# A change to a kernel

A Trainium2 kernel in Tile. Each change is traced through the code before it is run; then its result is given, and at the end why.

## The inputs

From the reference program:

~~~python
D_MODEL = 1024
BATCH = 1
SEQ = 512
DEPTH = 1
N_META = 16
SSM_WIDTH = D_MODEL // 2
SSM_GROUP = 16
SSM_GROUPS = SSM_WIDTH // SSM_GROUP
SSM_STATE = 64
MLSTM_WIDTH = D_MODEL // 2
MLSTM_HEADS = 4
MLSTM_HEAD_DIM = MLSTM_WIDTH // MLSTM_HEADS
MLSTM_CHUNK = 64
QK_CONV = 4
FFN_DIM = 2816
FFN_CONV = 3
NORM_EPS = 1e-6
PAD_LOG_INPUT_GATE = -1e4
IN_WIDTHS = (SSM_WIDTH, MLSTM_WIDTH, MLSTM_WIDTH, MLSTM_WIDTH, MLSTM_WIDTH, MLSTM_HEADS, MLSTM_HEADS, D_MODEL, D_MODEL)
IN_SPLITS = tuple(int(s) for s in np.cumsum(IN_WIDTHS)[:-1])
N_IN = int(sum(IN_WIDTHS))
HEAD_DIM = 64
N_HEADS = D_MODEL // HEAD_DIM
N_MOBA = N_HEADS // 4
N_FOX = (N_HEADS - N_MOBA) // 2
N_DIL = N_HEADS - N_MOBA - N_FOX
N_ALIBI = N_MOBA + N_DIL
MOBA_BLOCK = 256
MOBA_TOPK = 3
MOBA_QCHUNK = 32
FOX_QBLOCK = 128
DIL_PAIRS = ((128, 1), (512, 4), (2048, 16))
DIL_BLOCK = 128
D_FF = 4 * D_MODEL
QKV_COLS = 3 * D_MODEL
FOX_GATE_COLS = N_FOX * HEAD_DIM
W_MOBA = N_MOBA * HEAD_DIM
EPS = 1e-6
def setup_inputs(seed=0):
    out = dict(first_inputs(seed))
    for name, value in second_inputs(seed + 1).items():
        if name != "x":
            out[name + "_2"] = value
    return out
def setup_inputs(seed=0):
    import zlib
    import numpy as np
    out = dict(_drawn_inputs(seed))
    spreads = {}
    factors = {'g_mix_post': 3.292,
     'ssm_lambda_re': 8.0,
     'b_qk_conv': 4.444,
     'g_head_norm': 3.896,
     'g_ffn_pre': 3.214,
     'g_ffn_post': 4.757,
     'b_ffn_conv': 4.746,
     'attn_norm_2': 5.109,
     'b_forget_2': 3.489,
     'q_gain_2': 8.0,
     'k_gain_2': 8.0,
     'out_gain_2': 6.346,
     'mlp_norm_2': 4.356}
    for name, (base, spread) in spreads.items():
        noise = np.random.default_rng([zlib.crc32(name.encode()), seed]).standard_normal(out[name].shape)
        drawn = base * np.exp(spread * noise) if base else spread * noise
        out[name] = __import__('jax').numpy.asarray(drawn.astype(out[name].dtype))
    for name, factor in factors.items():
        out[name] = (out[name] * factor).astype(out[name].dtype)
    return out
~~~

## The kernel

This version passes the check below. Parts that the changes do not touch are left out, as marked.

~~~python
import math
from contextlib import ExitStack
import numpy as np
import concourse.bass as bass
import concourse.tile as tile
from concourse import mybir
from concourse._compat import with_exitstack
F = mybir.dt.float32
R = mybir.dt.float32r
I32 = mybir.dt.int32
AF = mybir.ActivationFunctionType
OP = mybir.AluOpType
PSUM = bass.MemoryType.PSUM
D = 1024
L = 528
S = 512
HF = 258
EPS = 1e-6
NEG = -1e30
G, NP, GH, NCH = 32, 64, 16, 66
VEC = {}
_n = 0
# ... lines 23 to 30 left out
NVEC = _n
# ... lines 32 to 37 left out
    def cols(a):
        a = a.reshape(-1)
        return a.reshape(-1, 128).T
    vec = np.zeros((128, NVEC), f4)
    def put(name, a):
        b, e = VEC[name]
        vec[: a.shape[0], b : b + a.shape[1]] = a
# ... lines 45 to 67 left out
    def tiles(w):
        k, m = w.shape
        return w.reshape(k // 128, 128, m // 128, 128).transpose(2, 1, 0, 3).reshape(m // 128, 128, k)
# ... lines 71 to 88 left out
    def tok(w):
        return w.reshape(8, 128, 256).transpose(1, 0, 2).reshape(128, 2048)
# ... lines 91 to 107 left out
OUT_SHAPE = (8, 128, S)
class Core:
    def __init__(self, tc, ctx, I, O, dbg=False):
# ... lines 111 to 114 left out
        self.cp = ctx.enter_context(tc.tile_pool(name="const", bufs=1))
        self.wp = ctx.enter_context(tc.tile_pool(name="weights", bufs=2))
        self.xp = ctx.enter_context(tc.tile_pool(name="xn", bufs=1))
        self.sp = ctx.enter_context(tc.tile_pool(name="small", bufs=2))
        self.ones = self.cp.tile([128, 1], F, name="ones")
        nc.vector.memset(self.ones, 1.0)
        self.vec = self.cp.tile([128, NVEC], F, name="vec")
        nc.scalar.dma_start(self.vec, I["vec"])
        warm = self.cp.tile([128, 1], F, name="warm")
        nc.scalar.activation(warm, self.ones, AF.Square)
        self.idn = self.cp.tile([128, 128], F, name="idn")
# ... lines 126 to 128 left out
        self.m4 = self.cp.tile([128, 128], F, name="m4")
        self.mB = self.cp.tile([16, 128], F, name="mB")
# ... lines 131 to 134 left out
        self.xh = self.xp.tile([128, 8, L], R, name="xh")
        self.xl = self.xp.tile([128, 8, L], R, name="xl")
    def dump(self, name, hi, lo=None):
        if not self.dbg or "dbg_" + name not in self.O:
            return
        o = self.O["dbg_" + name]
        self.nc.sync.dma_start(o[0], hi.bitcast(F) if lo is not None else hi)
        if lo is not None:
            self.nc.sync.dma_start(o[1], lo.bitcast(F))
    def v(self, name, c=0, n=1, p=128):
        b = VEC[name][0]
        return self.vec[:p, b + c : b + c + n]
    def split_w(self, src, n, eng=None):
        nc = self.nc
        self.wi += 1
        wp = self.wpx if self.wpx is not None and self.wi % 2 else self.wp
        raw = self.wp.tile([128, 1024], F, name="wr", tag="wr", bufs=3)
        nc.sync.dma_start(raw[:, :n], src)
        hi = wp.tile([128, 1024], R, name="wh", tag="wh", bufs=2)
        nc.scalar.copy(hi[:, :n], raw[:, :n])
        lo = wp.tile([128, 1024], R, name="wl", tag="wl", bufs=2)
        (eng or nc.vector).tensor_sub(lo[:, :n], raw[:, :n], hi[:, :n].bitcast(F))
        return hi.rearrange("p (k m) -> p k m", m=128), lo.rearrange("p (k m) -> p k m", m=128)
    def mm3(self, outs, w, kt, xh, xl, first=True, last=True):
        hi, lo = w
        for k in range(kt):
            for t, (a, x) in enumerate(((hi, xh), (hi, xl), (lo, xh))):
                for p, o in enumerate(outs):
                    self.nc.tensor.matmul(o, a[:, k, :], x(k, p), start=first and k == 0 and t == 0,
                                          stop=last and k == kt - 1 and t == 2)
    def rsqrt(self, v, n, out=None):
        nc, sp = self.nc, self.sp
        i = sp.tile([128, n], I32, name="rs_i", tag=f"rs_i{n}")
        nc.vector.tensor_scalar(i, v.bitcast(I32), 1, None, op0=OP.logical_shift_right)
        nc.vector.tensor_scalar(i, i, -1, 0x5F3759DF, op0=OP.mult, op1=OP.add)
        h = sp.tile([128, n], F, name="rs_h", tag=f"rs_h{n}")
        nc.vector.tensor_scalar_mul(h, v, -0.5)
        y = i.bitcast(F)
        a = sp.tile([128, n], F, name="rs_a", tag=f"rs_a{n}")
        for it in range(3):
# ... lines 175 to 177 left out
            y2 = out if last and out is not None else sp.tile([128, n], F, name="rs_y", tag=f"rs_y{n}")
# ... lines 179 to 181 left out
    def tok_rstd(self, ps, acc, starts, scale=1.0 / D):
        nc, n = self.nc, len(starts)
        for i, a in enumerate(acc):
            self.tok_sum(ps, a, starts, i == 0, i == len(acc) - 1)
        return self.tok_finish(ps, n, scale)
    def tok_sum(self, ps, a, starts, first, last):
        for j, s in enumerate(starts):
            self.nc.tensor.matmul(ps[:, j : j + 1], a[:, s : s + 128], self.ones, start=first and j == 0,
                                  stop=last, skip_group_check=True)
    def tok_finish(self, ps, n, scale=1.0 / D):
        nc = self.nc
        v = self.sp.tile([128, n], F, name="ms", tag=f"ms{n}")
        nc.vector.tensor_scalar(v, ps[:, :n], scale, EPS, op0=OP.mult, op1=OP.add)
        return self.rsqrt(v, n)
    def bcast_cols(self, cols, placed):
        for j, o in placed:
            self.nc.tensor.transpose(o, cols[:, j : j + 1].to_broadcast([128, 128]), self.idn)
    def exp_small(self, x, n):
        nc, sp = self.nc, self.sp
        def t(nm, d=F):
            return sp.tile([128, n], d, name=nm, tag=f"{nm}{n}", bufs=1)
# ... lines 203 to 219 left out
HEADTOK = (14, 270)
def mixer(c):
    nc, tc, I = c.nc, c.tc, c.I
    V, A, P = nc.vector, nc.scalar, nc.gpsimd
    xh, xl = c.xh, c.xl
    with ExitStack() as ctx:
        mp = ctx.enter_context(tc.tile_pool(name="mix", bufs=1))
        pd, pm = c.pd, c.pm
        def dense_ps():
            return pd.tile([128, 2, 512], F, name="d", tag="d")
        def misc():
            return pm.tile([128, 512], F, name="m", tag="m")
        hp = ctx.enter_context(tc.tile_pool(name="heads", bufs=1))
        dr = ctx.enter_context(tc.tile_pool(name="restack", bufs=2, space=bass.MemoryType.DRAM))
        fctx = ctx.enter_context(ExitStack())
        fs = fctx.enter_context(tc.tile_pool(name="front", bufs=1))
        ssm = Ssm(c, hp, fs, misc, dr)
        with tc.tile_pool(name="xin", bufs=7, side="right") as xi:
            xts = []
            for k in range(8):
                xt = xi.tile([128, L], F, name="xt")
# ... lines 241 to 246 left out
            for k in range(8):
                sq = xi.tile([128, L], F, name="sq", tag="sq" if k % 4 else f"acc{k}", bufs=2 if k % 4 else 1)
# ... lines 249 to 254 left out
        rstd = mp.tile([128, L], F, name="rstd")
        rst2 = mp.tile([128, 2, HF], F, name="rst2")
# ... lines 257 to 264 left out
        def proj_full(idx, eng=None):
            w = c.split_w(I["w1"][idx], 1024, eng)
            ps = dense_ps()
            c.mm3([ps[:, 0, :264], ps[:, 1, :264]], w, 8,
                  lambda k, p: xh[:, k, 264 * p : 264 * p + 264], lambda k, p: xl[:, k, 264 * p : 264 * p + 264])
            return ps
        def proj_part(src, n=1024, a=None, b=None):
            w = c.split_w(src, n)
            ps = dense_ps()
            if a is None:
                fa = lambda k, p: xh[:, k, HEADTOK[p] : HEADTOK[p] + HF]
                fb = lambda k, p: xl[:, k, HEADTOK[p] : HEADTOK[p] + HF]
            else:
                fa, fb = (lambda k, p: a[:, k, p]), (lambda k, p: b[:, k, p])
            c.mm3([ps[:, 0, :HF], ps[:, 1, :HF]], w, n // 128, fa, fb)
            return ps
        fs2 = fctx.enter_context(tc.tile_pool(name="front2", bufs=1))
# ... lines 282 to 286 left out
        for m in range(4):
            ps = proj_full(m, P)
            u = fs2.tile([128, 8, NCH], F, name="u", tag="sa", bufs=2)
# ... lines 290 to 309 left out
        bp = bctx.enter_context(tc.tile_pool(name="yb", bufs=1))
        ybh = bp.tile([128, 4, 2, HF], R, name="ybh")
        ybl = bp.tile([128, 4, 2, HF], R, name="ybl")
        cctx = ctx.enter_context(ExitStack())
        ml.cp = cctx.enter_context(tc.tile_pool(name="core", bufs=1))
        ml.consts()
        yctx = ctx.enter_context(ExitStack())
        yp = yctx.enter_context(tc.tile_pool(name="ya", bufs=1, side="right"))
        ya = hp.tile([128, 2, 4, 2, HF], R, name="ya", tag="A17")
        yah, yal = ya[:, 0], ya[:, 1]
        mgh = hp.tile([128, 8, 2, HF], R, name="mgh", tag="B18")
        mgl = [None] * 8
        def glu():
# ... lines 323 to 329 left out
            for m in range(4):
                ps = proj_part(I["wglu"][m], 512, yah, yal)
                sg = yp.tile([128, 2, HF], F, name="sg", tag="sg", bufs=2)
# ... lines 333 to 342 left out
        def merge(m):
            sig = []
            for j in range(2):
                ps = proj_part(I["w1"][20 + 2 * m + j])
                sg = hp.tile([128, 2, HF], F, name=f"sg{j}", tag="sig", bufs=6)
# ... lines 348 to 356 left out
            mgl[m] = hp.tile([128, 2, HF], R, name="mgl", tag="qkv", bufs=8)
# ... lines 358 to 377 left out
        c.x1 = y = c.ctx.enter_context(tc.tile_pool(name="resid", bufs=1, side="right")).tile(
            [128, 8, 2, HF], F, name="x1")
        c.wpx = c.fctx.enter_context(tc.tile_pool(name="fweights", bufs=2, side="right"))
        op = ctx.enter_context(tc.tile_pool(name="merge", bufs=2))
# ... lines 382 to 391 left out
        for m in range(8):
            xr = op.tile([128, 2, HF], F, name="xr", tag="xr", bufs=4)
            for p in range(2):
                nc.sync.dma_start(xr[:, p], I["hT"][m][:, HEADTOK[p] : HEADTOK[p] + HF])
            t = op.tile([128, 2, HF], F, name="pt", tag="pt", bufs=2)
# ... lines 397 to 402 left out
        rr = c.xp.tile([128, 2, HF], F, name="ffn_rstd", tag="rrow")
# ... lines 404 to 411 left out
def weave(gens, side=None, extra=()):
    n = len(gens) - len(extra)
    live, once = list(gens[:n]), list(gens[n:])
    while live or once:
        for g in list(live):
            if next(g, live) is live:
                live.remove(g)
        if side is not None:
            next(side, None)
        if once:
            next(once.pop(0))
class SumSq:
    def __init__(self, c, pool, n, count):
        self.c, self.pool, self.n, self.count, self.k = c, pool, n, count, 0
        self.parts = []
    def add(self, y, a=1):
        c = self.c
        if self.k == 0:
            sq = self.pool.tile([128, self.n], F, name="nacc", tag="nacc", bufs=1)
        else:
            sq = self.pool.tile([128, self.n], F, name="nsq", tag="nsq", bufs=2)
        c.nc.scalar.activation(sq if a == 1 else sq.rearrange("p (a b) -> p a b", a=a), y, AF.Square)
        if self.k in (0, self.count - 1):
            self.parts.append(sq)
        else:
            c.nc.gpsimd.tensor_add(self.parts[0], self.parts[0], sq)
        self.k += 1
class PostNorm(SumSq):
    def __init__(self, c, pool, n, count=8):
        super().__init__(c, pool, n, count)
    def finish(self, ps, outs, scale=1.0 / D):
        c = self.c
        n = self.n
        starts = (0, 128, 256, 384) if n == 512 else (0, 128, 256, 384, 388)
        cols = c.tok_rstd(ps, self.parts, starts, scale)
        if n == 512:
            c.bcast_cols(cols, [(j, outs[0][:, 128 * j : 128 * j + 128]) for j in range(4)])
        else:
            c.bcast_cols(cols, [(0, outs[0][:, 0:128]), (1, outs[0][:, 128:256]), (2, outs[0][:, 256:384])])
            c.bcast_cols(cols, [(j, outs[1][:, s - 256 : s - 128]) for j, s in ((2, 256), (3, 384), (4, 388))])
        return cols
class PreNorm(SumSq):
    def __init__(self, c, pool, n, g):
        super().__init__(c, pool, n, 8)
        self.g = g
    def split(self, k, x):
        c, n = self.c, self.n
        nc = c.nc
        h, l = (t[:, k, :n].rearrange("p (a b) -> p a b", a=2) for t in (c.xh, c.xl))
        nc.scalar.activation(h, x, AF.Copy, scale=c.v(self.g, k))
        nc.vector.scalar_tensor_tensor(l, x, c.v(self.g, k), h.bitcast(F), op0=OP.mult, op1=OP.subtract)
        self.add(x, 2)
    def finish(self, ps, starts):
        return self.c.tok_rstd(ps, self.parts, starts)
class Ssm:
    def __init__(self, c, pool, front, misc, dram):
        self.c, self.ss, self.misc, self.dr = c, front, misc, dram
        self.hp = pool
        ss = front
        self.rb = ss.tile([128, 2, G, GH], F, name="ssm_b", tag="t4", bufs=2)
        self.rc = ss.tile([128, 2, G, GH], F, name="ssm_c")
        self.CA = pool.tile([128, G, 9, GH], F, name="CA", tag="B18")
        self.X = pool.tile([128, NCH, 2, G], F, name="X", tag="A17")
        self.Yi = pool.tile([128, G, NCH], F, name="Yi")
        self.AR = pool.tile([128, 2, G], F, name="AR")
        self.AI = pool.tile([128, 2, G], F, name="AI")
        self.U, self.ws = {}, {}
    def pads(self):
        ss, dram = self.ss, self.dr
        z = ss.tile([GH, 896], F, name="z", tag="t4", bufs=2)
        self.c.nc.vector.memset(z, 0.0)
        self.kd = []
        for i in range(2):
            kd = dram.tile([GH, 1920], F, name="kd", tag=f"kd{i}", bufs=1)
            self.c.nc.scalar.dma_start(kd[:, :896], z)
            self.kd.append(kd)
    def load(self):
        nc, I = self.c.nc, self.c.I
        nc.sync.dma_start(self.rb.rearrange("p a g h -> p a (g h)"), I["ssm"][:, 0:2])
        nc.sync.dma_start(self.rc.rearrange("p a g h -> p a (g h)"), I["ssm"][:, 2:4])
    def t32(self, nm, n=G, dt=F):
        return self.ss.tile([128, n], dt, name=nm, tag=f"sm{n}", bufs=13)
    def coeffs(self):
        c, nc, ss = self.c, self.c.nc, self.ss
        V, A = nc.vector, nc.scalar
# ... lines 497 to 520 left out
        pr = ss.tile([128, 9, G], F, name="pr")
        pi = ss.tile([128, 9, G], F, name="pi")
# ... lines 523 to 526 left out
        for lo, n in ((1, 1), (2, 2), (4, 4)):
# ... lines 528 to 531 left out
            m1 = ss.tile([128, 4, G], F, name="m1", tag="cm", bufs=2)
# ... lines 533 to 535 left out
            m2 = ss.tile([128, 4, G], F, name="m2", tag="cm", bufs=2)
# ... lines 537 to 556 left out
        self.BB1 = ss.tile([128, G, GH], F, name="BB1")
        self.BB2 = ss.tile([128, G, GH], F, name="BB2")
        m3 = ss.tile([128, G, GH], F, name="m3", tag="m34")
        def bc(x):
            return x.unsqueeze(2).to_broadcast([128, G, GH])
# ... lines 562 to 564 left out
        m4 = ss.tile([128, G, GH], F, name="m4", tag="m34")
# ... lines 566 to 570 left out
        self.pis = ss.tile([128, 9, G], F, name="pis")
# ... lines 572 to 576 left out
    def powers(self):
        V = self.c.nc.vector
        t = self.fs2.tile([128, 2, 9, G], F, name="cpow", tag="ws", bufs=2)
        self.prs, self.pin = t[:, 0], t[:, 1]
        for o, x, a in ((self.prs, self.pr, self.c.v("sgn")), (self.pin, self.pi, -1.0)):
            V.tensor_scalar_mul(o.rearrange("p e g -> p (e g)"), x.rearrange("p e g -> p (e g)"), a)
    def table(self, eng, out, tmp, x1, x2, p1, p2, gs, e0, ne):
        n = 8
        shp = [128, n, ne, GH]
        def xb(x):
            return x[:, gs : gs + n].unsqueeze(2).to_broadcast(shp)
        def pb(p):
            return p[:, e0 : e0 + ne, gs : gs + n].rearrange("p e g -> p g e").unsqueeze(3).to_broadcast(shp)
        eng.tensor_tensor(tmp, xb(x2), pb(p2), op=OP.mult)
        eng.tensor_tensor(out, xb(x1), pb(p1), op=OP.mult)
        eng.tensor_tensor(out, out, tmp, op=OP.add)
    def prep(self, m, u, eng):
        c, nc, ss, misc = self.c, self.c.nc, self.ss, self.misc
        V, A, P = nc.vector, nc.scalar, nc.gpsimd
        gs = 8 * m
        U = self.U[m] = self.hp.tile([128, 8, NCH], F, name="U", tag="qkv", bufs=8)
        ud = self.dr.tile([8, 128, NCH], F, name="ud", tag="ud")
        nc.scalar.dma_start(ud.rearrange("r p c -> p r c"), u)
        nc.scalar.dma_start(U.rearrange("p g c -> p (g c)"), ud.rearrange("r (h g) c -> (r h) (g c)", g=8))
        wt = (ss.tile([128, 8, 8, GH], F, name="wt", tag="t4", bufs=2) if eng is V else
              self.fs2.tile([128, 8, 8, GH], F, name="wt", tag="tm", bufs=1))
        tmp = (ss if eng is V else self.fs2).tile([128, 8, 8, GH], F, name="tmp", tag="tt" if eng is V else "kt", bufs=1)
        self.table(eng, wt, tmp, self.BB1, self.BB2, self.pr, self.pis, gs, 0, 8)
        ws = self.fs2.tile([128, 8, 128], F, name="ws", tag="ws", bufs=2)
# ... lines 606 to 612 left out
    def inputs(self, m):
        c, nc, misc = self.c, self.c.nc, self.misc
        A = nc.scalar
# ... lines 616 to 622 left out
            def view(b, e):
                return ps[b:e, : 4 * NCH].rearrange("p (g c) -> p g c", c=NCH)
            def xv(b, e, s):
                return self.X[b:e, :, s, g0 : g0 + 4].rearrange("p c g -> p g c")
# ... lines 627 to 629 left out
    def ctable(self, m):
        tmp = self.ss.tile([128, 8, 9, GH], F, name="tmp", tag="t4", bufs=2)
        self.table(self.c.nc.vector, self.CA[:, 8 * m : 8 * m + 8], tmp, self.rc[:, 0], self.rc[:, 1], self.prs, self.pin,
                   8 * m, 0, 9)
    def kernel(self, m):
        c, nc, ss, misc = self.c, self.c.nc, self.ss, self.misc
        V, A, P = nc.vector, nc.scalar, nc.gpsimd
        gs = 8 * m
        U = self.U[m]
        ca = self.CA[:, gs : gs + 8]
        self.ctable(m)
        kt = self.fs2.tile([GH, 128, 8], F, name="kt", tag="kt", bufs=1)
# ... lines 642 to 648 left out
        dm = self.fs2.tile([GH, GH, 8], F, name="dm")
# ... lines 650 to 654 left out
        tm = self.fs2.tile([128, 128, 8], F, name="tm", tag="tm", bufs=1)
# ... lines 656 to 663 left out
    def recur(self):
        P, X = self.c.nc.gpsimd, self.X
        for k in range(1, NCH - 1):
            a = self.hp.tile([128, 2, G], F, name="ra", tag="ra", bufs=2)
            b = self.hp.tile([128, 2, G], F, name="rb", tag="rb", bufs=2)
            P.tensor_tensor(a, self.AR, X[:, k - 1], op=OP.mult)
            P.tensor_tensor(b, self.AI, X[:, k - 1, ::-1], op=OP.mult)
            P.tensor_tensor(a, a, X[:, k], op=OP.add)
            P.tensor_tensor(X[:, k], a, b, op=OP.add)
    def back(self, yp):
        c, nc, misc = self.c, self.c.nc, self.misc
        V, A = nc.vector, nc.scalar
        yas = yp.tile([128, 4, L], F, name="yas")
        for m in range(4):
            gs = 8 * m
            ys = yp.tile([128, 8, NCH], F, name="ys", tag="ys")
# ... lines 680 to 688 left out
            yt = yp.tile([128, 8, NCH], F, name="yt", tag="yt")
            yd = self.dr.tile([8, 128, NCH], F, name="yd", tag="ud")
# ... lines 691 to 696 left out
class Mlstm:
    TS = (0, 128, 256, 384, 400)
    SS = (0, 128, 256, 384, 512)
    PO = (0, 528, 928, 1200, 1344)
    def __init__(self, c, pool, misc, rstd, proj_full, proj_part, rst2):
        self.c, self.hd, self.misc, self.rstd, self.rst2 = c, pool, misc, rstd, rst2
        self.proj_full, self.proj_part = proj_full, proj_part
        self.ready = {}
    def gates(self, pg):
        c, nc, hd, misc = self.c, self.c.nc, self.hd, self.misc
        V, A, P = nc.vector, nc.scalar, nc.gpsimd
        raw = hd.tile([128, 8, 8], F, name="wgr")
        nc.scalar.dma_start(raw.rearrange("p k m -> p (k m)"), c.I["wg"])
        hi = c.wp.tile([128, 8, 128], R, name="wgh", tag="wh", bufs=2)
# ... lines 711 to 720 left out
        self.f = f = hd.tile([4, L], F, name="f", tag="h2", bufs=3)
        self.li = li = hd.tile([4, L], F, name="li", tag="qkv", bufs=8)
# ... lines 723 to 726 left out
    def rows(self, fs2):
        c, nc, hd, misc = self.c, self.c.nc, self.hd, self.misc
        V, A, P = nc.vector, nc.scalar, nc.gpsimd
        def row(nm):
            return hd.tile([4, L], F, name=nm, tag="h2", bufs=3)
        f, li = (fs2.tile([4, L], F, name=nm, tag="sa", bufs=2) for nm in ("f2", "li2"))
# ... lines 733 to 737 left out
        B = hd.tile([4, L], F, name="B", tag="qkv", bufs=8)
        V.tensor_tensor_scan(B, lf, lf, 0.0, op0=OP.add, op1=OP.bypass)
        V.tensor_sub(li, li, B)
        cm = hd.tile([4, L], F, name="cm")
# ... lines 742 to 752 left out
        self.Ac = hd.tile([128, 5, 4], F, name="Ac")
# ... lines 754 to 756 left out
        self.em = hd.tile([128, 5, 4], F, name="em")
        A.activation(self.em.rearrange("p i h -> p (i h)"), ps[:, 32:52], AF.Exp, scale=-1.0)
    def consts(self):
        c, nc, cp = self.c, self.c.nc, self.cp
        self.Vt = cp.tile([128, 5, 132], F, name="Vt")
        nc.vector.memset(self.Vt[:, :, 128:129], 1.0)
        self.m4, self.mB = c.m4, c.mB
    def conv(self, ps, ch, out):
        c, nc, hd = self.c, self.c.nc, self.hd
        V, A, P = nc.vector, nc.scalar, nc.gpsimd
        cv = hd.tile([128, 3 + L], F, name="cv", tag="h2", bufs=3)
        V.memset(cv[:, :3], 0.0)
        V.tensor_mul(cv[:, 3:].rearrange("p (a b) -> p a b", a=2), ps[:, :, :264],
                     self.rstd.rearrange("p (a b) -> p a b", a=2))
        y = hd.tile([128, L], F, name="cy", tag="h2", bufs=3)
        A.activation(y, cv[:, 3:], AF.Identity, scale=c.v("w_qk", 4 * ch + 3), bias=c.v("b_qk", ch))
        for i in (2, 1, 0):
            V.scalar_tensor_tensor(y, cv[:, i : i + L], c.v("w_qk", 4 * ch + i), y, op0=OP.mult, op1=OP.add)
        A.activation(out, y, AF.Silu)
    def proj(self, h):
        c, nc, hd = self.c, self.c.nc, self.hd
        V, A = nc.vector, nc.scalar
        q = hd.tile([128, L], F, name="q", tag="qkv", bufs=8)
        self.conv(self.proj_full(4 + 4 * h), h, q)
        yield
        k = hd.tile([128, L], F, name="k", tag="qkv", bufs=8)
# ... lines 783 to 785 left out
        v = hd.tile([128, L], F, name="v", tag="qkv", bufs=8)
# ... lines 787 to 790 left out
        sg = hd.tile([128, 2, HF], F, name="so", tag="sig", bufs=6)
# ... lines 792 to 794 left out
    def core(self, h, ybh, ybl):
        c, nc, hd, cp, misc = self.c, self.c.nc, self.hd, self.cp, self.misc
        V, A = nc.vector, nc.scalar
# ... lines 798 to 805 left out
        nb = cp.tile([128, L], F, name="nb", tag="nb", bufs=1)
        nm = cp.tile([128, 640], F, name="nm", tag="nm", bufs=1)
# ... lines 808 to 817 left out
        Pt = cp.tile([128, 1472], F, name="Pt", tag="Pt", bufs=1)
        sc = 128.0 ** -0.5
        for i in range(5):
            s, t0 = self.SS[i], (128 * i if i < 4 else 400)
            n, w = min(128, L - s), L - t0
            d = cp.tile([128, L], F, name="dw", tag="dw", bufs=2)
# ... lines 824 to 843 left out
        msn = hd.tile([128, 5], F, name="msn", tag="c5", bufs=8)
        den = hd.tile([128, 5], F, name="den", tag="c5", bufs=8)
        hb = cp.tile([128, 5, 128], F, name="hb", tag="hb", bufs=1)
# ... lines 847 to 851 left out
        r = hd.tile([128, 5], F, name="rr", tag="c5", bufs=8)
# ... lines 853 to 855 left out
        w2 = hd.tile([128, 5], F, name="w2", tag="c5", bufs=8)
# ... lines 857 to 873 left out
def c_log_sigmoid(c, row, f, n):
    V, A = c.nc.vector, c.nc.scalar
    e, w = row("ls_e"), row("ls_w")
    V.scalar_tensor_tensor(e, f, -1.0, f, op0=OP.mult, op1=OP.min)
    A.activation(e, e, AF.Exp)
    V.tensor_scalar_add(w, e, 1.0)
    V.scalar_tensor_tensor(e, w, -1.0, e, op0=OP.add, op1=OP.subtract)
    A.activation(w, w, AF.Ln)
    V.tensor_sub(w, w, e)
    V.scalar_tensor_tensor(e, f, 0.0, w, op0=OP.min, op1=OP.subtract)
    return e
def res(c, m):
    return c.x1[:, m, :, 2:HF]
def res_update(c, pool, m, y, g, rs, pre):
    V = c.nc.vector
    t = pool.tile([128, S], F, name="ru", tag="ru", bufs=2)
    if g is None:
        V.tensor_add(res(c, m), res(c, m), y.rearrange("p (a b) -> p a b", a=2))
    else:
        V.scalar_tensor_tensor(t, y, c.v(g, m), rs, op0=OP.mult, op1=OP.mult)
        c.nc.gpsimd.tensor_add(res(c, m), res(c, m), t.rearrange("p (a b) -> p a b", a=2))
    if pre is not None:
        pre.split(m, res(c, m))
def ffn(c, rr):
    nc, tc, I = c.nc, c.tc, c.I
    V, A, P = nc.vector, nc.scalar, nc.gpsimd
    xh, xl = c.xh, c.xl
    with ExitStack() as ctx:
        fp = ctx.enter_context(tc.tile_pool(name="ffn", bufs=2))
        pd, pm = c.pd, c.pm
        ah = fp.tile([128, 11, S], R, name="ah", bufs=1)
        al = fp.tile([128, 11, S], R, name="al", bufs=1)
        y = fp.tile([128, 8, S], F, name="fy", bufs=1)
        post = PostNorm(c, fp, S)
        def half(x):
            return lambda k, p: x[:, k, HF * p : HF * p + HF]
        def inner(x):
            return lambda k, p: x[:, k, : 2 * HF].rearrange("p (a b) -> p a b", a=2)[:, :, 2:]
        for ch in range(2):
            for j in range(11):
                f = 11 * ch + j
                w = c.split_w(I["wgu"][f, 0], 1024)
                ps = pd.tile([128, 2, 512], F, name="fg", tag="d")
                c.mm3([ps[:, 0, :HF], ps[:, 1, :HF]], w, 8, half(xh), half(xl))
                gs = fp.tile([128, 2, HF], F, name="gs")
                V.tensor_mul(gs, ps[:, :, :HF], rr)
                a = fp.tile([128, 2, 256], F, name="ga")
# ... lines 921 to 926 left out
                ps = pm.tile([128, 512], F, name="fm", tag="m")
                c.mm3([ps.rearrange("p (a b) -> p a b", a=2)], w, 8, inner(xh), inner(xl))
                t = fp.tile([128, 2, 256], F, name="gt")
# ... lines 930 to 934 left out
            for m in range(8):
                ps = pm.tile([128, 512], F, name="fm", tag="m")
# ... lines 937 to 945 left out
        rs = pm.tile([128, 512], F, name="fm", tag="m")
        post.finish(pm.tile([128, 512], F, name="fm", tag="m"), [rs])
# ... lines 948 to 950 left out
        cols = pre.finish(pm.tile([128, 512], F, name="fm", tag="m"), (0, 128, 256, 384))
        keep_rstd(c, cols, pm.tile([128, 512], F, name="fm", tag="m"))
        c.dump("x1", c.x1[:, :, :, 2:])
def keep_rstd(c, cols, ps):
    V, A = c.nc.vector, c.nc.scalar
    c.rcol = c.cp.tile([128, 4], F, name="rcol")
    c.rcol2 = c.cp.tile([128, 4], F, name="rcol2")
    V.tensor_copy(c.rcol, cols)
    V.tensor_mul(c.rcol2, cols, cols)
    c.rrow = c.xp.tile([128, S], F, name="rrow", tag="rrow")
    c.bcast_cols(cols, [(j, ps[:, 128 * j : 128 * j + 128]) for j in range(4)])
    A.copy(c.rrow, ps)
def attn(c):
    nc, tc, I = c.nc, c.tc, c.I
    V, A, P = nc.vector, nc.scalar, nc.gpsimd
    xh, xl = c.xh, c.xl
    with ExitStack() as ctx:
        ap = ctx.enter_context(tc.tile_pool(name="attn", bufs=2))
        pd = ctx.enter_context(tc.tile_pool(name="apd", bufs=3, space=PSUM))
        po_ = ctx.enter_context(tc.tile_pool(name="apo", bufs=1, space=PSUM))
        pm = ctx.enter_context(tc.tile_pool(name="apm", bufs=2, space=PSUM))
        def dense():
            return pd.tile([128, 512], F, name="ad", tag="ad")
        def scores():
            return pm.tile([128, 512], F, name="as", tag="as", bufs=2)
        def turned():
            return pm.tile([128, 512], F, name="at", tag="at", bufs=2)
        oT = {}
        yh = ap.tile([128, 5, S], R, name="yh", bufs=1)
        yl = ap.tile([128, 5, S], R, name="yl", bufs=1)
        identb = ap.tile([128, 128], mybir.dt.bfloat16, name="identb", bufs=1)
        V.tensor_copy(identb, c.idn)
        maskb = ap.tile([128, 128], mybir.dt.bfloat16, name="maskb", bufs=1)
# ... lines 984 to 986 left out
        qg8 = ap.tile([128, 8], F, name="qg8", bufs=1)
        V.tensor_scalar_mul(qg8, c.v("q_gain", 0, 8), 0.125)
        dr = ctx.enter_context(tc.tile_pool(name="cumrow", bufs=1, space=bass.MemoryType.DRAM))
# ... lines 990 to 1004 left out
        def values(ch):
            pss = [dense(), dense()]
            yield from tokproj(I["wqkv"][ch, 2], pss)
            vv = ap.tile([128, 4, 4, 2, 64], R, name="vv", tag="vv", bufs=2)
            for tt in range(4):
                p = pss[tt // 2][:, 256 * (tt % 2) : 256 * (tt % 2) + 256].rearrange("p (h d) -> p h d", d=64)
                A.activation(vv[:, tt, :, 0], p, AF.Copy, scale=c.rcol[:, tt : tt + 1])
                V.scalar_tensor_tensor(vv[:, tt, :, 1], p, c.rcol[:, tt : tt + 1], vv[:, tt, :, 0].bitcast(F),
                                       op0=OP.mult, op1=OP.subtract)
            vs[ch] = vv
            yield
        def qk(ch, s):
            pss = [dense(), dense()]
            yield from tokproj(I["wqkv"][ch, s], pss)
            ms = c.sp.tile([128, 16], F, name="qms", tag="qms")
            o = ap.tile([128, 4, 256], F, name="qn", tag="qn", bufs=3)
            for b in range(2):
                A.copy(o[:, 2 * b : 2 * b + 2].rearrange("p a b -> p (a b)"), pss[b])
                sq = ap.tile([128, 8, 64], F, name="sq", tag="sq", bufs=1)
                ov = o[:, 2 * b : 2 * b + 2].rearrange("p t (h d) -> p (t h) d", d=64)
                P.tensor_mul(sq, ov, ov)
                V.tensor_reduce(ms[:, 8 * b : 8 * b + 8], sq, axis=mybir.AxisListType.X, op=OP.add)
            w = c.sp.tile([128, 16], F, name="qw", tag="qw")
            V.tensor_mul(w.rearrange("p (t h) -> p t h", h=4), ms.rearrange("p (t h) -> p t h", h=4),
                         c.rcol2.unsqueeze(2).to_broadcast([128, 4, 4]))
            V.tensor_scalar(w, w, 1.0 / 64, EPS, op0=OP.mult, op1=OP.add)
            r = c.rsqrt(w, 16)
            V.tensor_mul(ms.rearrange("p (t h) -> p t h", h=4), r.rearrange("p (t h) -> p t h", h=4),
                         c.rcol.unsqueeze(2).to_broadcast([128, 4, 4]))
            for b in range(2):
                ov = o[:, 2 * b : 2 * b + 2].rearrange("p t (h d) -> p (t h) d", d=64)
                V.tensor_mul(ov, ov, ms[:, 8 * b : 8 * b + 8].unsqueeze(2).to_broadcast([128, 8, 64]))
            qn[ch, s] = o
            yield
        st = {}
        def stacks(pair):
            ch, pr = divmod(pair, 2)
            pq, pk = turned(), turned()
            for s, dst in ((0, pq), (1, pk)):
                for tt in range(4):
                    nc.tensor.transpose(dst[:, 128 * tt : 128 * tt + 128],
                                        qn[ch, s][:, tt, 128 * pr : 128 * pr + 128], c.idn)
            for e in range(2):
                me, ot = (slice(0, 64), slice(64, 128)) if e == 0 else (slice(64, 128), slice(0, 64))
                qs = ap.tile([128, S], R, name="qs", tag="qs", bufs=3)
                kh = ap.tile([128, S], R, name="kh", tag="kh", bufs=3)
                kl = ap.tile([128, S], R, name="kl", tag="kl", bufs=3)
                b = VEC["k_gain"][0] + pair
                g = c.vec[me, b : b + 1]
                A.activation(kh[me], pk[me], AF.Copy, scale=g)
                V.scalar_tensor_tensor(kl[me], pk[me], g, kh[me].bitcast(F), op0=OP.mult, op1=OP.subtract)
                nc.scalar.dma_start(kh[ot].bitcast(F), kh[me].bitcast(F))
                nc.scalar.dma_start(kl[ot].bitcast(F), kl[me].bitcast(F))
                g = qg8[me, pair : pair + 1]
                A.activation(qs[me], pq[me], AF.Copy, scale=g)
                V.scalar_tensor_tensor(qs[ot], pq[me], g, qs[me].bitcast(F), op0=OP.mult, op1=OP.subtract)
                st[2 * pair + e] = qs, kh, kl
        off = (0, 128, 384, 768)
        prob = {}
        def softmax(h):
            qs, kh, kl = st.pop(h)
            fox = 4 <= h < 10
            tab = ap.tile([128, S], F, name="tab", tag="tab", bufs=3)
            if fox:
                nc.sync.dma_start(tab, ncum[h - 4 : h - 3].to_broadcast([128, S]))
            else:
                nc.sync.dma_start(tab, I["tab"][h if h < 4 else h - 6])
            p = ap.tile([128, 1280], F, name="p", tag="p", bufs=3)
            mx = c.sp.tile([128, 4], F, name="mx", tag="mx")
            den = c.sp.tile([128, 4], F, name="den", tag="dn")
            for i in range(4):
                n = 128 * (i + 1)
                ps = scores()
                q = qs[:, 128 * i : n]
                nc.tensor.matmul(ps[:, :n], q, kh[:, :n], start=True, stop=False)
                if fox:
                    nc.tensor.matmul(ps[:, 128 * i : n], identb, maskb, start=False, stop=False,
                                     skip_group_check=True)
                nc.tensor.matmul(ps[:, :n], q, kl[:, :n], start=False, stop=True)
                t = tab[:, :n] if fox else tab[:, 384 - 128 * i :]
                V.tensor_tensor_reduce(out=p[:, off[i] : off[i] + n], in0=ps[:, :n], in1=t, scale=1.0, scalar=-3e38,
                                       op0=OP.add, op1=OP.max, accum_out=mx[:, i : i + 1])
                yield
            V.tensor_scalar_mul(mx, mx, -1.0)
            for i in range(4):
                pi = p[:, off[i] : off[i] + 128 * (i + 1)]
                A.activation(pi, pi, AF.Exp, bias=mx[:, i : i + 1], accum_out=den[:, i : i + 1])
            V.reciprocal(den, den)
            for i in range(4):
                pi = p[:, off[i] : off[i] + 128 * (i + 1)]
                P.tensor_scalar(pi, pi, den[:, i : i + 1], 1.0, op0=OP.mult, op1=OP.mult)
            prob[h] = p
            yield
        def mix(h):
            p = prob.pop(h)
            po = po_.tile([128, 512], F, name="ao", tag="ao")
            pair, e = divmod(h, 2)
            vv = vs[h // 4]
            for j in range(4):
                pt = turned()
                n = 512 - 128 * j
                for i in range(j, 4):
                    nc.tensor.transpose(pt[:, 128 * (i - j) : 128 * (i - j) + 128],
                                        p[:, off[i] + 128 * j : off[i] + 128 * j + 128], c.idn)
                ph = ap.tile([128, S], R, name="ph", tag="ph", bufs=2)
                pl = ap.tile([128, S], R, name="pl", tag="pl" if j else "pl0", bufs=2 if j else 1)
                A.copy(ph[:, :n], pt[:, :n])
                V.tensor_sub(pl[:, :n], pt[:, :n], ph[:, :n].bitcast(F))
                yield
                o, a = po[:, 128 * j :], vv[:, j, h % 4].rearrange("p a d -> p (a d)")
                nc.tensor.matmul(o, a, ph[:, :n], start=j == 0, stop=False, skip_group_check=True)
                if j:
                    nc.tensor.matmul(o, a, pl[:, :n], start=False, stop=False, skip_group_check=True)
                else:
                    last = (o, a, pl)
            nc.tensor.matmul(*last, start=False, stop=True, skip_group_check=True)
            r, f = (slice(64 * x, 64 * x + 64) for x in (e, 1 - e))
            t = ap.tile([128, S], F, name="osum", tag="nsq", bufs=2)
            A.copy(t[r], po[f])
            if e == 0:
                oT[pair] = ap.tile([128, S], F, name="oT", tag="oT", bufs=5)
            V.tensor_add(oT[pair][r], po[r], t[r])
            yield
        def normed(b, n, oh, ol):
            post = PostNorm(c, ap, S, n)
            for j in range(n):
                post.add(oT[b + j])
            rs = turned()
            post.finish(turned(), [rs], 1.0 / (128 * n))
            for j in range(n):
                m = b + j
                o = oT.pop(m)
                V.scalar_tensor_tensor(o, o, c.v("out_gain", m), rs, op0=OP.mult, op1=OP.mult)
                if b == 2:
                    P.tensor_mul(o, o, sig[j])
                A.copy(oh[:, m, :S], o)
                V.tensor_sub(ol[:, m, :S], o, oh[:, m, :S].bitcast(F))
        sig = {}
        def slices(ps, w, kt, a, b, step):
            hi, lo = w
            for k in range(kt):
                for t, (x, y) in enumerate(((hi, a), (hi, b), (lo, a))):
                    nc.tensor.matmul(ps, x[:, k], y[:, k, :S], start=k == 0 and t == 0, stop=k == kt - 1 and t == 2)
                if k % step == step - 1 and k < kt - 1:
                    yield
        def gate(m):
            ps = dense()
            yield from slices(ps, c.split_w(I["wgf"][m], 1024), 8, xh, xl, 2)
            sg = ap.tile([128, S], F, name="sgf", tag="sgf", bufs=3)
            V.tensor_mul(sg, ps, c.rrow)
            A.activation(sg, sg, AF.Sigmoid)
            sig[m] = sg
            yield
        def out_part(m):
            ps = dense()
            yield from slices(ps, c.split_w(I["wo2"][m][:, :640], 640), 5, yh, yl, 2)
            V.tensor_add(res(c, m), res(c, m), ps.rearrange("p (a b) -> p a b", a=2))
            yield
        def forget():
            raw = ap.tile([128, 8, 6], F, name="wfr", bufs=1)
            nc.scalar.dma_start(raw.rearrange("p k m -> p (k m)"), I["wf"])
            hi = c.wp.tile([128, 8, 128], R, name="wfh", tag="wh", bufs=2)
            P.memset(hi.bitcast(F), 0.0)
            A.copy(hi[:, :, :6], raw)
            V.tensor_sub(hi[:, :, 64:70], raw, hi[:, :, :6].bitcast(F))
            ps = dense()
            for k in range(8):
                for x in (xh, xl):
                    nc.tensor.matmul(ps, hi[:, k], x[:, k, :S], start=k == 0 and x is xh, stop=k == 7 and x is xl)
            def row(nm):
                return ap.tile([6, S], F, name=nm, tag="sgf", bufs=3)
            f = row("f2")
            A.copy(f, ps[64:70])
            V.tensor_add(f, f, ps[:6])
            V.tensor_mul(f, f, c.rrow[:6])
            V.tensor_scalar_add(f, f, c.v("b_f2", 0, 1, 6))
            lf = c_log_sigmoid(c, row, f, S)
            cum = row("cum")
            V.tensor_tensor_scan(cum, lf, lf, 0.0, op0=OP.add, op1=OP.bypass)
            V.tensor_scalar_mul(cum, cum, -1.0)
            d = dr.tile([6, S], F, name="ncum")
            nc.scalar.dma_start(d, cum)
            return d
        for g in (qk(0, 0), qk(0, 1), values(0)):
            for _ in g:
                pass
        ncum = forget()
        def fillers():
            for ch in range(1, 4):
                yield from qk(ch, 0)
                yield from qk(ch, 1)
                yield from values(ch)
            for m in range(3):
                yield from gate(m)
            for m in range(8):
                yield from out_part(m)
        fill = fillers()
        def run(g):
            if g is not None:
                next(g, None)
        stacks(0)
        lag = 2
        for h in range(16 + lag):
            sm = softmax(h) if h < 16 else None
            mx = mix(h - lag) if h >= lag else None
            for step in range(6):
                if step < 5:
                    run(sm)
                run(mx)
                if h < 16:
                    run(fill)
            if h % 2 and h < 15:
                stacks((h + 1) // 2)
            if h == 3 + lag:
                normed(0, 2, yh, yl)
            if h == 13:
                normed(2, 3, yh, yl)
        normed(5, 3, xh, xl)
        for _ in fill:
            pass
        pre = PreNorm(c, ap, S, "mlp_norm")
        for m in range(8):
            w = c.split_w(I["wo2"][m][:, 640:], 384)
            ps = dense()
            c.mm3([ps], w, 3, lambda k, p: xh[:, 5 + k, :S], lambda k, p: xl[:, 5 + k, :S])
            V.tensor_add(res(c, m), res(c, m), ps.rearrange("p (a b) -> p a b", a=2))
            if m < 5:
                pre.split(m, res(c, m))
        for m in range(5, 8):
            pre.split(m, res(c, m))
        cols = pre.finish(turned(), (0, 128, 256, 384))
        keep_rstd(c, cols, turned())
        c.dump("x2", c.x1[:, :, :, 2:])
def mlp(c):
    nc, tc, I = c.nc, c.tc, c.I
    V, A, P = nc.vector, nc.scalar, nc.gpsimd
    xh, xl = c.xh, c.xl
    with ExitStack() as ctx:
        fp = ctx.enter_context(tc.tile_pool(name="mlp", bufs=3))
        c.wpx = ctx.enter_context(tc.tile_pool(name="mweights", bufs=2))
        pds = [ctx.enter_context(tc.tile_pool(name=f"mpd{i}", bufs=4, space=PSUM)) for i in range(2)]
        count = iter(range(1000))
        def dense():
            i = next(count)
            return pds[i % 2 if i > 3 else 0].tile([128, 512], F, name="mp", tag="mp")
        ah = fp.tile([128, 16, S], R, name="mah", bufs=1)
        al = fp.tile([128, 16, S], R, name="mal", bufs=1)
        for ch in range(2):
            for j in range(16):
                w = c.split_w(I["wup"][16 * ch + j], 1024)
                ps = dense()
                c.mm3([ps], w, 8, lambda k, p: xh[:, k, :S], lambda k, p: xl[:, k, :S])
                t = fp.tile([128, S], F, name="mt")
                V.scalar_tensor_tensor(t, ps, 0.0, c.rrow, op0=OP.max, op1=OP.mult)
                A.activation(t, t, AF.Square)
                A.copy(ah[:, j], t)
                V.tensor_sub(al[:, j], t, ah[:, j].bitcast(F))
            for m in range(8):
                ps = dense()
                for k0 in (0, 8):
                    w = c.split_w(I["wd2"][ch, m][:, 128 * k0 : 128 * k0 + 1024], 1024)
                    c.mm3([ps], w, 8, lambda k, p: ah[:, k0 + k], lambda k, p: al[:, k0 + k],
                          first=k0 == 0, last=k0 == 8)
                pv = ps.rearrange("p (a b) -> p a b", a=2)
                if ch == 0:
                    V.tensor_add(res(c, m), res(c, m), pv)
                else:
                    t = fp.tile([128, 2, 256], F, name="mo")
                    V.tensor_add(t, res(c, m), pv)
                    nc.sync.dma_start(c.O["out"][m], t.rearrange("p a b -> p (a b)"))
@with_exitstack
def build(ctx, tc, I, O, dbg=False, stages=3):
    c = Core(tc, ctx, I, O, dbg)
    with ExitStack() as c.fctx:
        c.pd = c.fctx.enter_context(tc.tile_pool(name="pd", bufs=2, space=PSUM))
        c.pm = c.fctx.enter_context(tc.tile_pool(name="pm", bufs=4, space=PSUM))
        rr = mixer(c)
        if stages == 1:
            return
        ffn(c, rr)
        c.wpx = None
    if stages == 2:
        return
    attn(c)
    mlp(c)
def kernel(**inputs):
    import concourse.bacc as bacc
    from concourse.bass_utils import run_bass_kernel_spmd
    arrays = layout(inputs)
    nc = bacc.Bacc("TRN2", target_bir_lowering=False, num_devices=1)
    I = {k: nc.dram_tensor(f"in_{k}_dram", v.shape, F, kind="ExternalInput").ap() for k, v in arrays.items()}
    O = {"out": nc.dram_tensor("out_0_dram", OUT_SHAPE, F, kind="ExternalOutput").ap()}
    with tile.TileContext(nc, schedule_with_timeline_sim=True) as tc:
        build(tc, I, O)
    r = run_bass_kernel_spmd(nc, [{f"in_{k}_dram": v for k, v in arrays.items()}], core_ids=[0])
    got = r.results[0]["out_0_dram"]
    return np.ascontiguousarray(got.reshape(D, S).T)[None]
~~~

## The check

Each version is built for the chip and then run in the instruction-level simulator with its race detector on. The run must end, and the outputs must be finite and agree with the reference within bounds. A version can fail by a data race, a semaphore race, a deadlock, NaN or inf, wrong values, a read of memory that it has not written, or a refusal by the build. The simulator fills memory that was never written with NaN and refuses most reads of bytes that still belong to an earlier tile. Tile gives a tile its slot at its first write; tiles of one tag take their slots in the order in which the code first writes them, while other ready work may be reordered; a deadlock over slots is found when the kernel is built. The race detector takes semaphore waits and drains, with what follows from them, as order. Queue order serves between TensorE's matmuls and transposes, except in the row-tile case below; on another engine it does not order a compute instruction's write after an earlier compute instruction's read, whatever the distance. It also counts as data races, when nothing orders them, two engines on one PSUM bank and 32-partition quadrant, reads included; two matmuls from different row tiles of one tiling mode into one bank and quadrant; and two Pool instructions in which different Q7 cores both read or both write the same 16 partitions, the cores being counted from each operand's start partition. A wait on an engine's compute instruction covers its earlier compute instructions. Most reads of SBUF or PSUM bytes last written under another tensor's name are refused, padding included.

## Change 1, to the kernel above

~~~diff
--- before.py
+++ after.py
@@ -1203,7 +1203,7 @@
             if g is not None:
                 next(g, None)
         stacks(0)
-        lag = 2
+        lag, done = 2, 0
         for h in range(16 + lag):
             sm = softmax(h) if h < 16 else None
             mx = mix(h - lag) if h >= lag else None
@@ -1211,13 +1211,14 @@
                 if step < 5:
                     run(sm)
                 run(mx)
-                if h < 16:
+                while done < 5.6 * (h + (step + 1) / 6):
                     run(fill)
+                    done += 1
             if h % 2 and h < 15:
                 stacks((h + 1) // 2)
             if h == 3 + lag:
                 normed(0, 2, yh, yl)
-            if h == 13:
+            if h == 15:
                 normed(2, 3, yh, yl)
         normed(5, 3, xh, xl)
         for _ in fill:
~~~

### Trace

1. The hunks.
 - `lag, done = 2, 0` adds a Python counter and touches no memory.
 - `while done < 5.6 * (h + (step + 1) / 6): run(fill); done += 1` replaces one filler per step under `h < 16`. It alters where `qk`, `values`, `gate` and `out_part` slices are issued (tags "ad", "qn", "vv", "sgf"; reads of `yh`/`yl`).
 - `if h == 15:` replaces `if h == 13:`. It moves `normed(2, 3, yh, yl)`, which writes `yh[:, 2..4]` and `yl[:, 2..4]`, pops `oT[2..4]` and reads `sig[0..2]`.

2. Filler counts. Before: six per h, so 6(h+1) at the end of h, 84 after h=13 and 96 after h=15. After: the smallest integer not below 5.6(h+1): 6 after h=0, 12 after h=1, 23 after h=3, 45 after h=7, 79 after h=13, 84 after h=14, 90 after h=15, 101 after h=17. Within h=15 the targets are 84.93, 85.87, 86.8, 87.73, 88.67 and 89.6, so fillers 85 to 90 run one per step.

3. Lengths of fillers. `slices` with kt=8, step=2 yields after k=1, 3, 5, so `gate` takes 4 advances and three gates take 12. With kt=5 it yields after k=1 and 3, so `out_part` takes 3. `tokproj` is left out; call the nine projections together T advances. T can be bounded from the passing code. `normed(2, 3)` ran after 84 advances and does `P.tensor_mul(o, o, sig[j])`; `sig[2]` is set in advance T+12, so T+12 ≤ 84. The first `out_part` multiplies k=2 in advance T+14, reading `yh[:, 2]`, which `normed(2, 3)` writes; that had to come after 84, so T+14 ≥ 85. Hence T is 71 or 72; nine equal projections of 8 give 72.

4. Does the slower rate starve `stacks` of `qn` (a Python lookup)? With 8 per projection, `stacks(2)` at the end of h=3 needs 16 advances and has 23. `stacks(4)` at the end of h=7 needs 40 and has 45. `stacks(6)` at the end of h=11 needs 64 and has 68. These close on the counts.

5. Does `vs[h // 4]` exist for `mix`? `mix(4)` starts at h=6 with 34 done against 24; `mix(8)` at h=10 with 56 against 48; `mix(12)` at h=14 with 79 against 72. All are satisfied.

6. Does holding `oT` longer exhaust its five slots? Pairs 0 and 1 are popped after h=5. By the end of h=15, `mix(12)` and `mix(13)` have run, so pairs 2, 3, 4, 5, 6 are live: exactly five. Pair 7 is created at h=16 in `mix(14)`, after `normed(2, 3)` has issued its last reads of pairs 2 to 4. `oT[pair] = ap.tile(..., tag="oT", bufs=5)` closes it. The three `sgf` slots hold `sig[0..2]`, and no later tile takes that tag, so the later read is safe.

7. Slot reuse in "qn" (3) and "vv" (2): `qn[2,1]` is written near advance 40 over `qn[1,0]`, last read in `stacks(3)` at the end of h=5 (34 done). `vv` of chunk 2 comes near advance 48, over chunk 0, last read by `mix(3)` in h=5. Delaying fillers only widens these gaps.

8. Are all `out_part` reads still behind `normed(2, 3)`? The gates end at advance T+12, 84 at most, so by the end of h=14. In h=15, advance 85 issues the first output slice over k=0, 1 (with T=72); those chunks were written by `normed(0, 2, yh, yl)` after h=5. Advance 86, at h=15 step 1, runs `nc.tensor.matmul(ps, x[:, k], y[:, k, :S], ...)` with y=`yh` at k=2 and 3. Advance 87 reads k=4, and 88 to 90 are all of `out_part(1)`. With T=71 these reads come one advance sooner.

9. Who has written `yh[:, 2:5]` by then? The only writes of those chunks are `A.copy(oh[:, m, :S], o)` and the matching `V.tensor_sub` in `normed(2, 3)`, now called after the six steps of h=15. Tile derives a dependency from code order, so this read gains no wait on the later write; rather, the later write must wait for the read. `yh` was given its slot by `normed(0, 2)`, but chunks 2 to 4 of it are unwritten. The matmul therefore reads bytes never written under that name.

10. Weighing. Slots, dictionary lookups and projection deadlines all close. The premature read at h=15 follows for either permitted T and on every schedule. NaN in `res` would be only its consequence. The forecast is a read of memory not yet written, met first in `out_part(0)`.

Verdict before the run: it reads memory that it has not written, or goes out of bounds (chance of passing: 4 in 100).

### Result

The version read memory that it had not written, or went out of bounds.

~~~text
RuntimeError: Attempt to read data for sbuf tensor yh_8295 (id: 990) accessed memory that's potentially conflicting with
  - ah_5210 (line 904, id: 652)
~~~

## Trying a fix

Steps 8 and 9 found this fault. The refused read is of yh_8295 (id 990), at bytes last written as ah_5210 (line 904, id 652). The repair must place normed(2, 3) after sig[2] and before chunk 2 is read; only the end of h=14 does both.

~~~diff
--- before.py
+++ after.py
@@ -1219,5 +1219,5 @@
             if h == 3 + lag:
                 normed(0, 2, yh, yl)
-            if h == 15:
+            if h == 14:
                 normed(2, 3, yh, yl)
         normed(5, 3, xh, xl)
~~~

At the end of h=14, 5.6 * 15 gives 84 advances. The three gates are complete for T of 71 or 72, and the first read of chunk 2 is advance 85 or 86. Pairs 2 to 4 are complete since h=11 and free their slots earlier. The remaining risk is a rounding of 5.6 * 15 above 84, which adds one advance and would be harmless for T=72, or a fault that the stopped run hid. Chance of passing: 93 in 100.

The patched version passed the check.

The patched version passed, which confirms that `normed(2, 3, yh, yl)` at the end of h=14 cures the fault; it was not run on a chip. The slower filler rate stays; the call comes one h earlier than the change set it. "only the end of h=14 does both" holds among the ends of an h: any point after advance T+12 and before T+14 would also serve.

## Why change 1 failed

The check refuses most reads of bytes last written under another tensor's name, this matmul's read among them, and a write placed later in code order cannot supply an earlier read. Before the change, 84 advances stood ahead of the call at h == 13, and no output slice read chunk 2 before advance 85. A chip would be harmed too: by the code, `out_part(0)` and `out_part(1)` would add products of stale data into the residual (not run).

The trace in hindsight. Steps 8 and 9 decided it, and the pass of the patched version, which moves nothing but the call, bears them out.

Step 10 is false in "NaN in `res` would be only its consequence": the message places `ah` under those bytes, so the contents are an earlier tile's data, not the NaN fill of memory never written.

The other counts hold on recount: 84 after h=14, 90 after h=15, five live `oT` pairs, gates of 4 advances, output parts of 3. The value T rests on the left-out `tokproj`, but step 3's bound of 71 or 72 gives the fault either way. No second fault showed.

To carry over. When a generator's pace or the position of a producing call changes, count the advances to the first consumer slice and check that the producer's call stands before it in code order, chunk by chunk; the part of a tile that is not yet written may still hold another tile's bytes.
